# A change to a kernel

A Trainium2 kernel in Tile for eight cores. Each change is traced through the code before it is run; then its result is given, and at the end why.

## The inputs

From the reference program:

~~~python
D_MODEL = 2048
BATCH = 1
SEQ = 512
DEPTH = 1
CTX_LEN = 256
GRID_W = 64
D_MIX = D_MODEL
GLA_HEADS = 4
GLA_DK = 128
GLA_DV = 256
GLA_KW = GLA_HEADS * GLA_DK
GLA_VW = GLA_HEADS * GLA_DV
GATE_RANK = 16
GATE_NORM = 16.0
CHUNK = 64
CONV_W = D_MIX - GLA_VW
CONV_K = 3
FFN_HIDDEN = -(-8 * D_MODEL // (3 * 256)) * 256
IN_COLS = 2 * GLA_KW + 2 * GLA_VW + 2 * GATE_RANK + 3 * CONV_W
EPS = 1e-6
kernel_name = "hymba_style_gla_shortconv_flow_block"
_drawn_inputs = setup_float32
def setup_float32(seed: int = 0) -> dict:
    key = jax.random.key(0)
    ks = jax.random.split(key, 24)
    nrm = lambda k, shape, s: jax.random.normal(k, shape, jnp.float32) * s
    D, L = D_MODEL, DEPTH
    return {
        "x": nrm(ks[0], (BATCH, SEQ, D), 1.0),
        "c": nrm(ks[1], (BATCH, D), 1.0),
        "ctx": nrm(ks[2], (BATCH, CTX_LEN, D), 1.0),
        "c_ctx": nrm(ks[3], (D,), 1.0),
        "w_mod": nrm(ks[4], (L, D, 6 * D), 0.5 * D ** -0.5),
        "b_mod": nrm(ks[5], (L, 6 * D), 0.01),
        "norm1_g": 1.0 + nrm(ks[6], (L, D), 0.05),
        "norm2_g": 1.0 + nrm(ks[7], (L, D), 0.05),
        "w_in": nrm(ks[8], (L, D, IN_COLS), D ** -0.5),
        "w_gate_f": nrm(ks[9], (L, GATE_RANK, GLA_KW), GATE_RANK ** -0.5),
        "b_gate_f": nrm(ks[10], (L, GLA_KW), 0.1),
        "w_gate_b": nrm(ks[11], (L, GATE_RANK, GLA_KW), GATE_RANK ** -0.5),
        "b_gate_b": nrm(ks[12], (L, GLA_KW), 0.1),
        "gla_norm_g": 1.0 + nrm(ks[13], (L, GLA_DV), 0.05),
        "conv_w": nrm(ks[14], (L, CONV_K, CONV_W), CONV_K ** -0.5),
        "w_out": nrm(ks[15], (L, D_MIX, D), D_MIX ** -0.5),
        "w_ffn_gate": nrm(ks[16], (L, D, FFN_HIDDEN), D ** -0.5),
        "w_ffn_up": nrm(ks[17], (L, D, FFN_HIDDEN), D ** -0.5),
        "w_ffn_down": nrm(ks[18], (L, FFN_HIDDEN, D), FFN_HIDDEN ** -0.5),
        "final_g": 1.0 + nrm(ks[19], (D,), 0.05),
    }
def setup_float32(seed=0):
    import zlib
    import numpy as np
    out = dict(_drawn_inputs(seed))
    spreads = {}
    factors = {'ctx': 3.25,
     'c_ctx': 4.959,
     'b_mod': 3.826,
     'norm2_g': 3.762,
     'w_gate_f': 3.641,
     'b_gate_f': 8.0,
     'w_gate_b': 3.18,
     'b_gate_b': 8.0,
     'gla_norm_g': 7.403}
    for name, (base, spread) in spreads.items():
        noise = np.random.default_rng([zlib.crc32(name.encode()), seed]).standard_normal(out[name].shape)
        drawn = base * np.exp(spread * noise) if base else spread * noise
        out[name] = __import__('jax').numpy.asarray(drawn.astype(out[name].dtype))
    for name, factor in factors.items():
        out[name] = (out[name] * factor).astype(out[name].dtype)
    return out
def setup_inputs():
    return {k: jnp.asarray(v).astype(jnp.bfloat16) for k, v in setup_float32(0).items()}
~~~

## The kernel

This version passes the check below. Parts that the changes do not touch are left out, as marked.

~~~python
import concourse.bass as bass
from concourse import mybir
AX = ("core_a", "core_b", "hbm")
G = [list(range(8))]
ACT = mybir.ActivationFunctionType
ALU = mybir.AluOpType
BF = mybir.dt.bfloat16
F32 = mybir.dt.float32
D = 2048
EPS = 1e-6
def input_shard_spec():
    return {
        "norm1_g": (None, AX),
        "norm2_g": (None, AX),
        "w_gate_f": (None, None, ("core_a", "core_b")),
        "b_gate_f": (None, ("core_a", "core_b")),
        "w_gate_b": (None, None, ("core_a", "core_b")),
        "b_gate_b": (None, ("core_a", "core_b")),
        "gla_norm_g": (None, "hbm"),
        "conv_w": (None, None, AX),
        "w_out": (None, None, AX),
        "w_ffn_down": (None, None, AX),
        "final_g": (AX,),
    }
def kernel(tc, ins, outs):
    nc = tc.nc
    V, S, T, GP, SP = nc.vector, nc.scalar, nc.tensor, nc.gpsimd, nc.sync
    KB = 1024
    pid = SP.partition_id()
    pidg = GP.partition_id()
    from contextlib import ExitStack
    with ExitStack() as es:
        ar = es.enter_context(tc.sbuf_pool(name="arena", bufs=1))
        ps = es.enter_context(tc.psum_pool(name="psum", bufs=8))
        region = {"M": [172 * KB, 195 * KB], "E": [195 * KB, 208 * KB - 32], "L": [195 * KB, 208 * KB - 32],
                  "C": [164 * KB, 172 * KB], "A": [122 * KB, 148 * KB]}
        placed = {}
        def at(off, shape, dt, name, bufs=None):
            return ar.tile(shape, dt, name=name, tag=name, offset=off, bufs=bufs)
        def sb(shape, dt, name, bufs=1, r="M"):
            if name not in placed:
                n = 1
                for v_ in shape[1:]:
                    n *= v_
                n *= 4 if dt == F32 else 2
                n = (n + 31) // 32 * 32 * bufs
                placed[name] = region[r][0]
                region[r][0] += n
                assert region[r][0] <= region[r][1], (name, r, region)
            return at(placed[name], shape, dt, name, bufs)
        def pt(shape, dt=F32, name="ps"):
            return ps.tile(shape, dt, name=name, tag="ps")
        x_d = ins["x"].rearrange("o (t p) d -> p (o t) d", p=128)
        ctx_d = ins["ctx"].rearrange("o (t p) d -> p (o t) d", p=128)
        wm_d = ins["w_mod"].rearrange("o (k p) (g c) -> p (o k) g c", p=128, g=6)
        wi_d = ins["w_in"].rearrange("o (k p) c -> p (o k) c", p=128)
        wo_d = ins["w_out"].rearrange("o (k p) c -> p (o k) c", p=128)
        wg_d = ins["w_ffn_gate"].rearrange("o (k p) c -> p (o k) c", p=128)
        wu_d = ins["w_ffn_up"].rearrange("o (k p) c -> p (o k) c", p=128)
        wd_d = ins["w_ffn_down"].rearrange("o (k p) c -> p (o k) c", p=128)
        out_d = outs[0].rearrange("o (t p) d -> p (o t) d", p=128)
        hist = []
        pe_last = [None]
        def pe(i):
            if pe_last[0] is not None:
                dep(i, pe_last[0])
            pe_last[0] = i
            return i
        def mm_(*a, **k):
            return pe(T.matmul(*a, **k))
        def tr_(*a, **k):
            return pe(T.transpose(*a, **k))
        def dep(after, before, sync=False):
            c = mybir.DependencyClass.Sync if sync else mybir.DependencyClass.NoSync
            r = mybir.DependencyReason.DATA if sync else mybir.DependencyReason.SCHED_ONLY
            tc.add_manual_dep(after.ins, before.ins.name, mybir.DependencyInfo(c, r), reason="order by hand")
        win = [6]
        def ld(out, in_, after=None):
            i = SP.dma_start(out=out, in_=in_)
            if len(hist) >= win[0]:
                dep(i, hist[-win[0]], True)
            if after is not None:
                dep(i, after, True)
            hist.append(i)
            return i
        S.preload_act_table_set("natural_log_exp_and_others")
        wA = at(24 * KB, [128, 16, 2, 256], BF, "wA")
        xr = at(40 * KB, [96, D], BF, "xr")
        def load_wA(k0, k1):
            for k in range(k0, k1, 4):
                for g in range(2):
                    SP.dma_start(out=wA[:, k : k + 4, g, :], in_=wm_d[:, k : k + 4, g, bass.ds(pid * 256, 256)])
        SP.dma_start(out=xr[0:64, :], in_=ins["x"].rearrange("o t d -> (o t) d")[bass.ds(pid * 64, 64), :])
        SP.dma_start(out=xr[64:96, :], in_=ins["ctx"].rearrange("o t d -> (o t) d")[bass.ds(pid * 32, 32), :])
        load_wA(0, 8)
        crow = sb([32, 128], BF, "crow")
        SP.dma_start(out=crow[0:16, :], in_=ins["c"].rearrange("o (k q) -> (o k) q", q=128))
        SP.dma_start(out=crow[16:32, :], in_=ins["c_ctx"].rearrange("(k q) -> k q", q=128))
        vrow = sb([22, 128], BF, "vrow")
        SP.dma_start(out=vrow[0:12, :], in_=ins["b_mod"].rearrange("o (g c) -> (o g) c", g=6)[:, bass.ds(pid * 256, 256)])
        load_wA(8, 16)
        w_in = {}
        wlr = at(72 * KB, [128, 16, 32], BF, "wlr")
        hcol = (pid // 2) * 128
        def load_in(name, off, col, after=None):
            w_in[name] = at(off, [128, 16, 128], BF, "w_" + name)
            for k in range(0, 16, 4):
                ld(w_in[name][:, k : k + 4, :], wi_d[:, k : k + 4, bass.ds(col, 128)], after=after)
        ident = sb([128, 128], BF, "ident")
        identf = sb([128, 128], F32, "identf")
        GP.memset(identf[:], 0.0)
        GP.affine_select(out=identf[:], in_=identf[:], compare_op=ALU.not_equal, fill=1.0, base=0,
                         pattern=[[-1, 128]], channel_multiplier=1)
        GP.tensor_copy(ident[:], identf[:])
        epsc = sb([128, 1], F32, "epsc")
        GP.memset(epsc[:], EPS)
        def rsqrt(o, i, tmp, scale=1.0):
            S.activation(tmp, i, ACT.Ln, scale=scale, bias=epsc[0 : i.shape[0], :])
            S.activation(o, tmp, ACT.Exp, scale=-0.5)
        GP.dma_start(out=vrow[12:14, :], in_=ins["norm1_g"].rearrange("o (i q) -> (o i) q", q=128))
        GP.dma_start(out=vrow[14:16, :], in_=ins["norm2_g"].rearrange("o (i q) -> (o i) q", q=128))
        GP.dma_start(out=vrow[16:17, :], in_=ins["b_gate_f"][:, :])
        GP.dma_start(out=vrow[17:18, :], in_=ins["b_gate_b"][:, :])
        GP.dma_start(out=vrow[18:19, :], in_=ins["gla_norm_g"][:, :])
        GP.dma_start(out=vrow[19:22, :], in_=ins["conv_w"].rearrange("o j c -> (o j) c"))
        wgt = sb([32, 2, 128], BF, "wgt")
        V.memset(wgt[:], 0.0)
        GP.dma_start(out=wgt[0:16, 0, :], in_=ins["w_gate_f"].rearrange("o r c -> (o r) c"))
        GP.dma_start(out=wgt[16:32, 1, :], in_=ins["w_gate_b"].rearrange("o r c -> (o r) c"))
# ... lines 130 to 132 left out
        GP.affine_select(out=maskf[:], in_=maskf[:], compare_op=ALU.is_ge, fill=0.0, base=0,
                         pattern=[[1, 128]], channel_multiplier=-1)
        GP.memset(maskf[0:64, 64:128], 0.0)
        GP.memset(maskb[:], 1.0)
        GP.affine_select(out=maskb[:], in_=maskb[:], compare_op=ALU.is_ge, fill=0.0, base=0,
                         pattern=[[-1, 128]], channel_multiplier=1)
# ... lines 139 to 148 left out
        GP.affine_select(out=sel4[:], in_=sel4[:], compare_op=ALU.is_ge, fill=0.0, base=0,
                         pattern=[[-2, 4]], channel_multiplier=1)
        GP.affine_select(out=sel4[:], in_=sel4[:], compare_op=ALU.is_ge, fill=0.0, base=1,
                         pattern=[[2, 4]], channel_multiplier=-1)
        bsel = sb([4, 4, 128], BF, "bsel", r="E")
        GP.memset(bsel[:], 1.0)
        GP.affine_select(out=bsel[:], in_=bsel[:], compare_op=ALU.is_equal, fill=0.0, base=0,
                         pattern=[[-1, 4], [0, 128]], channel_multiplier=1)
# ... lines 157 to 164 left out
        hm = at(104 * KB, [128, 16, 64], BF, "hm")
        hmc = at(106 * KB, [128, 16, 32], BF, "hmc")
# ... lines 167 to 198 left out
        for k in range(16):
            for g in range(2):
                for i in range(2):
                    mm_(pm[g][i][:], lhsT=wA[:, k, g, i * 128 : i * 128 + 128], rhs=csT[:, :, k],
                             start=k == 0, stop=k == 15)
        ab = sb([128, 2, 2, 2], F32, "ab")
        for i in range(2):
            V.tensor_scalar(ab[:, i, 0, :], pm[1][i][:], bsc1[:, i : i + 1], vec[:, 12 + i : 13 + i], ALU.add, ALU.mult)
            abl = V.tensor_scalar(ab[:, i, 1, :], pm[0][i][:], vec[:, i : i + 1], None, ALU.add)
        aball = sb([128, 8, 2, 2, 2], F32, "aball")
        ld(wlr[:], wi_d[:, :, 3072:3104], after=abl)
        load_in("v", 68 * KB, pid * 128 + 1024, after=abl)
        load_in("k", 73 * KB, hcol + 512)
        load_in("q", 77 * KB, hcol)
        load_in("g", 81 * KB, pid * 128 + 2048)
        win[0] = 4
        load_in("cc", 85 * KB, pid * 128 + 4128)
        load_in("cx", 89 * KB, pid * 128 + 5152)
        load_in("cb", 93 * KB, pid * 128 + 3104)
        xown = sb([128, 4, 256], BF, "xown", r="E")
        ld(xown[:], x_d[:, :, bass.ds(pid * 256, 256)])
        rows = sb([1, 2, 256], BF, "rows")
        ld(rows[:, 0, :], ins["b_mod"][:, bass.ds(pid * 256 + 5 * D, 256)])
        ld(rows[:, 1, :], ins["final_g"].rearrange("(o c) -> o c", o=1))
        wm3 = at(0, [128, 16, 3, 256], BF, "wm3")
        for g in range(3):
            for k in range(0, 16, 4):
                ld(wm3[:, k : k + 4, g, :], wm_d[:, k : k + 4, 2 + g, bass.ds(pid * 256, 256)])
        with tc.collective(replica_groups=G, shared_outs=[hx[:], aball[:]], sems=3) as cc:
            n = [cc.remote_dma_broadcast_einops(hx[:, :, half * 8 : half * 8 + 8, :], hm[:, half * 8 : half * 8 + 8, :],
                                                remote_sem=cc.sems[half], repeat="R p k t -> S p R k t")
                 for half in range(2)]
            na = cc.remote_dma_broadcast_einops(aball[:].rearrange("p r i k w -> p r (i k w)"),
                                                ab[:].rearrange("p i k w -> p (i k w)"),
                                                remote_sem=cc.sems[2], repeat="R p f -> S p R f")
            for half in range(2):
                cc.wait_inc(cc.sems[half], n[half], acquire=[hx[:, :, half * 8 : half * 8 + 8, :]])
            cc.wait_inc(cc.sems[2], na, acquire=[aball[:]])
        def vec_of(kind, w, t):
            return aball[:].rearrange("p r i k w -> p (r i) k w")[:, :, kind, w].unsqueeze(2).to_broadcast([128, 16, t])
        wla = at(108 * KB, [128, 2, 16, 32], BF, "wla")
        b16 = at(110 * KB, [128, 2, 16], BF, "b16")
        for w in range(2):
            GP.tensor_tensor(wla[:, w], wlr[:], vec_of(0, w, 32), ALU.mult)
            GP.tensor_copy(b16[:, w, :], aball[:].rearrange("p r i k w -> p (r i) k w")[:, :, 1, w])
        lown = sb([32, 96], BF, "lown")
        lT = sb([32, 8, 96], BF, "lT", r="A")
        hT = at(44 * KB, [128, 16, 768], BF, "hT")
        def relayout(w, src, c0, n):
            for k in range(16):
                R, i = divmod(k, 2)
                o = hT[:, k, c0 : c0 + n].rearrange("p (r t) -> p r t", r=8)
                a_, b_ = aball[:, R, i, 0, w : w + 1], aball[:, R, i, 1, w : w + 1]
                if k % 3 == 2:
                    S.activation(o, src[:, :, k, :], ACT.Identity, scale=a_, bias=b_)
                else:
                    V.tensor_scalar(o, src[:, :, k, :], a_, b_, ALU.mult, ALU.add)
        pw = pt([128, 512])
        for i in range(14):
            mm_(pw[:], lhsT=ident[:], rhs=hm[:, 0:8, :], start=True, stop=True)
        relayout(0, hx, 0, 512)
        v_sb = sb([128, 6, 128], BF, "v_sb", r="A")
        def proj_v(p, t0, ts):
            for t in ts:
                for k in range(16):
                    mm_(p[:, t, :], lhsT=hT[:, k, (t0 + t) * 128 : (t0 + t) * 128 + 128], rhs=w_in["v"][:, k, :],
                        start=t == 0 and k == 0, stop=k == 15, skip_group_check=True)
        def proj(name, c0, n):
            p = pt([128, n])
            for k in range(16):
                mm_(p[:], lhsT=w_in[name][:, k, :], rhs=hT[:, k, c0 : c0 + n], start=k == 0, stop=k == 15)
            return p
        pvx = pt([128, 4, 128])
        proj_v(pvx, 0, [0, 1, 2, 3])
        S.copy(v_sb[:, 0:4, :], pvx[:])
        pl = pt([32, 98])
        for w, (src, c0, c1) in enumerate(((hm, 0, 64), (hmc, 64, 96))):
            for k in range(16):
                mm_(pl[:, c0:c1], lhsT=wla[:, w, k, :], rhs=src[:, k, :], start=w == 0 and k == 0, stop=k == 15,
                    skip_group_check=True)
        for k in range(16):
            mm_(pl[:, 96:98], lhsT=wlr[:, k, :], rhs=b16[:, :, k], start=False, stop=k == 15, skip_group_check=True)
        nlb = sb([32, 2], F32, "nlb")
        V.tensor_scalar_mul(nlb[:], pl[:, 96:98], -1.0)
        V.tensor_scalar(lown[:, 0:64], pl[:, 0:64], -1.0, nlb[:, 0:1], ALU.mult, ALU.add)
        V.tensor_scalar(lown[:, 64:96], pl[:, 64:96], -1.0, nlb[:, 1:2], ALU.mult, ALU.add)
        with tc.collective(replica_groups=G, shared_outs=[hc[:], lT[:]], sems=2) as cc:
            n1 = cc.remote_dma_broadcast_einops(hc[:], hmc[:], remote_sem=cc.sems[1], repeat="R p k t -> S p R k t")
            n0 = cc.remote_dma_broadcast_einops(lT[:], lown[:], remote_sem=cc.sems[0], repeat="R p f -> S p R f")
            cc.wait_inc(cc.sems[1], n1, acquire=[hc[:]])
            cc.wait_inc(cc.sems[0], n0, acquire=[lT[:]])
        wout = at(148 * KB, [128, 16, 256], BF, "wout")
        for k in range(0, 16, 4):
            ld(wout[:, k : k + 4, :], wo_d[:, k : k + 4, :])
        wgm = at(24 * KB, [128, 16, 640], BF, "wgm")
        wum = at(0, [128, 16, 640], BF, "wum")
        wgx = at(20 * KB, [128, 16, 128], BF, "wgx")
        wux = at(76 * KB, [128, 16, 128], BF, "wux")
        def load_ffn(dst, src, c0, c1, k0=0, k1=16, after=None):
            win[0] = 3 if c0 == 0 else 2
            for k in range(k0, k1, 4):
                ld(dst[:, k : k + 4, c0:c1], src[:, k : k + 4, bass.ds(pid * 640 + c0, c1 - c0)], after=after)
        win[0] = 3
        load_ffn(wgm, wg_d, 0, 256)
        load_ffn(wgm, wg_d, 256, 640, 0, 8)
        def exch(cc, items, order=None):
            k = len(items)
            n = [None] * k
            for i in order or list(range(k)) + [~i for i in range(k)]:
                dst, src, pat = items[i] if i >= 0 else items[~i]
                if i >= 0:
                    n[i] = cc.remote_dma_broadcast_einops(dst, src, remote_sem=cc.sems[i], repeat=pat or "R p f -> S p R f")
                else:
                    cc.wait_inc(cc.sems[~i], n[~i], acquire=[dst])
        fq = []
        def fill_proj(name, evict):
            hold = []
            def step(k):
                if k == 0:
                    hold.append(pt([128, 512]))
                mm_(hold[0][:], lhsT=w_in[name][:, k, :], rhs=hT[:, k, 0:512], start=k == 0, stop=k == 15)
                if k == 15:
                    evict(hold[0])
            fq.extend((lambda k=k: step(k)) for k in range(16))
        def fill(n):
            for _ in range(min(n, len(fq))):
                fq.pop(0)()
        SEG = [(0, 512), (512, 256)]
        gla = [dict() for _ in range(2)]
        for d in range(2):
# ... lines 329 to 331 left out
            gla[d]["dec"] = sb([128, 12], F32, f"dec{d}")
        def softplus():
            last = None
            for d in range(2):
                for seg in (1, 0):
                    c0, n = SEG[seg]
                    p = pt([128, n])
                    mm_(p[:], lhsT=wgt[:, d, :], rhs=lT[:, :, 0:64] if seg == 0 else lT[:, :, 64:96], start=True, stop=True)
                    last = S.activation(gla[d]["nla"][:, c0 : c0 + n], p[:], ACT.Softplus, bias=nbg[:, d : d + 1])
                    V.tensor_tensor_scan(gla[d]["cum"][:, c0 : c0 + n], smask[:, 0:n], gla[d]["nla"][:, c0 : c0 + n], 0.0,
                                         ALU.mult, ALU.add)
            dep(S.preload_act_table_set("natural_log_exp_and_others"), last, True)
        def gates():
            for d in range(2):
                g = gla[d]
                cu = g["cum"][:].rearrange("p (c t) -> p c t", t=64)
                ddc = g["dd"][:].rearrange("p (c t) -> p c t", t=64)
                last = cu[:, :, 63:64]
                S.activation(g["dec"][:], last.rearrange("p c o -> p (c o)"), ACT.Exp, scale=-1.0 / 16)
                base = (100 + 11 * d + (3 if d == 0 else 6)) * KB
                if d == 0:
                    V.tensor_tensor(ddc, cu, last.to_broadcast([128, 12, 64]), ALU.subtract)
                    src = g["cum"]
                else:
                    V.tensor_tensor(g["dd"][:], g["cum"][:], g["nla"][:], ALU.subtract)
                    V.tensor_tensor(g["nla"][:, 0:512].rearrange("p (c t) -> p c t", t=64),
                                    last[:, 0:8, :].to_broadcast([128, 8, 64]), ddc[:, 0:8, :], ALU.subtract)
                    src = g["nla"]
                g["ekd"] = at(base, [128, 768], BF, f"ekd{d}")
                g["ek"] = at(base + 1536, [128, 512], BF, f"ek{d}")
                S.activation(g["ekd"][:], g["dd"][:], ACT.Exp, scale=(1.0 if d == 0 else -1.0) / 16)
                S.activation(g["eq"][:], src[:, 0:512], ACT.Exp, scale=-1.0 / 16)
                S.activation(g["ek"][:], src[:, 0:512], ACT.Exp, scale=1.0 / 16)
        kT = sb([128, 768], BF, "kT", r="A")
        qT = sb([128, 512], BF, "qT", r="A")
        qe = [sb([128, 512], BF, f"qe{d}", r="A") for d in range(2)]
        ke = [sb([128, 512], BF, f"ke{d}", r="A") for d in range(2)]
        kd = [sb([128, 768], BF, f"kd{d}", r="A") for d in range(2)]
        kdt = [sb([128, 6, 128], BF, f"kdt{d}", r="A") for d in range(2)]
        sprev = [sb([128, 8, 128], BF, f"sprev{d}", r="A") for d in range(2)]
        scm = [sb([128, 4, 128], BF, f"scm{d}", r="A") for d in range(2)]
        dsp = [[None] * 12 for _ in range(2)]
        def k_evict(seg, p):
            c0, n = SEG[seg]
            sl = slice(c0, c0 + n)
            S.copy(kT[:, sl], p[:])
            for d in range(2):
                V.tensor_mul(kd[d][:, sl], kT[:, sl], gla[d]["ekd"][:, sl])
                if seg == 0:
                    V.tensor_mul(ke[d][:], kT[:, sl], gla[d]["ek"][:, 0:512])
        def k_states(seg, gap):
            c0, n = SEG[seg]
            nt = n // 128
            t0 = c0 // 128
            dp = [[pt([128, 4, 128]) for _ in range(2)]] * 2 if seg == 1 else [None, None]
            def turn(d):
                pk = pt([128, nt, 128], BF)
                for t in range(nt):
                    tr_(pk[:, t, :], kd[d][:, c0 + t * 128 : c0 + t * 128 + 128], ident[:])
                (V.tensor_copy if seg == 1 and d == 0 else S.copy)(kdt[d][:, t0 : t0 + nt, :], pk[:])
            def outer(d):
                if dp[d] is None:
                    dp[d] = [pt([128, 4, 128]) for _ in range(2)]
                o = 2 * d if seg == 1 else 0
                for t in range(nt):
                    for e in range(2):
                        b = e * 64
                        dsp[d][c0 // 64 + 2 * t + e] = dp[d][e][:, o + t, :]
                        mm_(dp[d][e][:, o + t, :], lhsT=kdt[d][b : b + 64, t0 + t, :],
                            rhs=v_sb[b : b + 64, t0 + t, :], start=True, stop=True)
            turn(0)
            fill(gap)
            turn(1)
            outer(0)
            fill(gap)
            outer(1)
        state = [None, None]
        seqs = ([8, 9, 10, 11] + list(range(8)), [11, 10, 9, 8] + list(range(7, -1, -1)))
        def recur(steps):
            for n in steps:
                for d in range(2):
                    c = seqs[d][n]
                    st = state[d]
                    if n >= 4:
                        S.copy(sprev[d][:, c, :], st[:])
                    if n == 11:
                        continue
                    new = sb([128, 128], F32, f"st{d}", bufs=3, r="A")
                    if st is None:
                        V.tensor_copy(new[:], dsp[d][c])
                    else:
                        V.scalar_tensor_tensor(new[:], st[:], gla[d]["dec"][:, c : c + 1], dsp[d][c], ALU.mult, ALU.add)
                    state[d] = new
        pkx = proj("k", 0, 512)
        relayout(1, hc, 512, 256)
        softplus()
        gates()
        pq = proj("q", 0, 512)
        pvc = pt([128, 2, 128])
        proj_v(pvc, 4, [0, 1])
        S.copy(v_sb[:, 4:6, :], pvc[:])
        pkc = proj("k", 512, 256)
        k_evict(1, pkc)
        k_evict(0, pkx)
        S.mul(qT[:], pq[:], 128 ** -0.5)
        for d in range(2):
            V.tensor_mul(qe[d][:], qT[:], gla[d]["eq"][:])
        pg = proj("g", 0, 512)
        gs = sb([128, 512], BF, "gs", r="C")
        silu = S.activation(gs[:], pg[:], ACT.Silu)
        dep(S.preload_act_table_set("natural_log_exp_and_others"), silu, True)
        ccs = sb([128, 512], F32, "ge", r="C")
        up = sb([128, 8, 66], F32, "up", r="C")
        yv = sb([128, 8, 64], F32, "yv", r="C")
        yc = [sb([128, 256], BF, f"yc{h}", r="E") for h in range(2)]
        GP.memset(up[:], 0.0)
        done = {}
        def ev_cx(p):
            V.tensor_mul(up[:, :, 1:65], p[:].rearrange("p (r w) -> p r w", w=64), ccs[:].rearrange("p (r w) -> p r w", w=64))
            S.mul(yv[:], up[:, :, 1:65], vec[:, 20:21])
            V.scalar_tensor_tensor(yv[:], up[:, :, 0:64], vec[:, 19:20], yv[:], ALU.mult, ALU.add)
            V.scalar_tensor_tensor(yv[:], up[:, :, 2:66], vec[:, 21:22], yv[:], ALU.mult, ALU.add)
        def ev_cb(p):
            for h in range(2):
                done["yc"] = V.tensor_mul(yc[h][:], p[:, h * 256 : h * 256 + 256],
                                          yv[:].rearrange("p r w -> p (r w)")[:, h * 256 : h * 256 + 256])
        fill_proj("cc", lambda p: S.copy(ccs[:], p[:]))
        fill_proj("cx", ev_cx)
        fill_proj("cb", ev_cb)
        k_states(1, 3)
        recur(range(0, 4))
# ... lines 463 to 476 left out
        for d in range(2):
            for t in range(4):
                mm_(po[:, t * 128 : t * 128 + 128], lhsT=v_sb[:, t, :], rhs=scm[d][:, t, :], start=first, stop=False,
                    skip_group_check=True)
                first = False
        for n in range(8):
            for d in range(2):
                c = n if d == 0 else 7 - n
                mm_(po[:, c * 64 : c * 64 + 64], lhsT=sprev[d][:, c, :], rhs=qe[d][:, c * 64 : c * 64 + 64],
                    start=False, stop=n == 7 and d == 1, skip_group_check=True)
        osq = sb([128, 512], BF, "osq", r="E")
        S.activation(osq[:], po[:], ACT.Square)
        og = [sb([128, 256], BF, f"og{h}", r="E") for h in range(2)]
        for h in range(2):
            V.scalar_tensor_tensor(og[h][:], po[:, h * 256 : h * 256 + 256], vec[:, 18:19],
                                   gs[:, h * 256 : h * 256 + 256], ALU.mult, ALU.mult)
        fill(4)
        pss = pt([1, 512])
        mm_(pss[:], lhsT=onesb[:, 0:1], rhs=osq[:], start=True, stop=True)
        oss = sb([1, 512], F32, "oss", r="E")
        S.copy(oss[:], pss[:])
        mo = [at((156 + 4 * h) * KB, [128, 8, 256], BF, f"mo{h}") for h in range(2)]
        oss8 = sb([8, 512], F32, "oss8")
        xT = at(81 * KB, [128, 2, 512], BF, "xT")
        for i in range(2):
            p = pt([128, 512], BF)
            for t in range(4):
                tr_(p[:, t * 128 : t * 128 + 128], xown[:, t, i * 128 : i * 128 + 128], ident[:])
            V.tensor_copy(xT[:, i, :], p[:])
        fill(99)
        sh2a = sb([128, 8, 2], F32, "sh2a")
        sh2o = sb([128, 2], F32, "sh2o")
        mc = [at((68 + 4 * h) * KB, [128, 8, 256], BF, f"mc{h}") for h in range(2)]
        pr = pt([128, 6])
        pw = pt([128, 512])
        def warm(n):
            for _ in range(n):
                mm_(pw[:], lhsT=ident[:], rhs=xT[:, 0, :], start=True, stop=True)
        def gemv(g):
            for i in range(2):
                for k in range(16):
                    mm_(pr[:, g * 2 + i : g * 2 + i + 1], lhsT=wm3[:, k, g, i * 128 : i * 128 + 128],
                        rhs=csT[:, 0, k : k + 1], start=k == 0, stop=k == 15)
                    if k % 8 == 7 and g != 1:
                        warm(1)
        gemv(1)
        V.tensor_add(sh2o[:], pr[:, 2:4], vec[:, 6:8])
        with tc.collective(replica_groups=G, shared_outs=[t[:] for t in mo + mc + [oss8]], sems=5) as cc:
            exch(cc, [(mo[0][:], og[0][:], None), (oss8[:], oss[:], "R p f -> S (R p) f"), (mo[1][:], og[1][:], None),
                      (mc[0][:], yc[0][:], None), (mc[1][:], yc[1][:], None)],
                 [0, 1, 2, 3, 4, ~1, ~0, ~2, ~3, ~4])
        p4 = pt([4, 512])
        mm_(p4[:], lhsT=sel4[:], rhs=oss8[:], start=True, stop=True)
        r4 = at(100 * KB, [4, 512], BF, "r4")
        r4f = at(105 * KB, [4, 512], F32, "r4f")
        rsqrt(r4[:], p4[:], r4f[:])
        warm(2)
        gemv(0)
        rb = at(101 * KB, [128, 2, 4, 256], BF, "rb")
        for h in range(2):
            for j in range(2):
                p = pt([128, 2, 256])
                for e in range(2):
                    mm_(p[:, e, :], lhsT=bsel[:, 2 * j + e, :], rhs=r4[:, h * 256 : h * 256 + 256], start=True, stop=True)
                (S.copy if j == 0 else V.tensor_copy)(rb[:, h, 2 * j : 2 * j + 2, :], p[:])
        warm(2)
        gemv(2)
# ... lines 544 to 547 left out
        V.tensor_mul(s2[:], s2[:], vec[:, 14:16])
        load_ffn(wgm, wg_d, 256, 640, 8, 16, after=done["yc"])
        load_ffn(wum, wu_d, 0, 256)
        wgt2 = at(164 * KB, [128, 16, 256], BF, "wgt2")
        for k in range(0, 16, 4):
            ld(wgt2[:, k : k + 4, :], wm_d[:, k : k + 4, 5, bass.ds(pid * 256, 256)])
        xn = [sb([128, 2, 256], F32, f"xn{h}") for h in range(2)]
        mm = [sb([128, 2, 256], BF, f"mm{h}") for h in range(2)]
# ... lines 556 to 559 left out
        for h in range(2):
            for R in range(8):
                V.tensor_mul(mo[h][:, R, :], mo[h][:, R, :], rb[:, h, R // 2, :])
        xsq = {}
        for h in range(2):
            hs = slice(h * 256, h * 256 + 256)
            pmix = [pt([128, 256]) for _ in range(2)]
            for c, src in ((8, mc[h]), (0, mo[h])):
                for i in range(2):
                    for R in range(8):
                        mm_(pmix[i][:], lhsT=wout[:, c + R, i * 128 : i * 128 + 128], rhs=src[:, R, :],
                            start=c == 8 and R == 0, stop=c == 0 and R == 7)
            for i in range(2):
                V.scalar_tensor_tensor(xn[h][:, i, :], pmix[i][:], gt1[:, i : i + 1], xT[:, i, hs], ALU.mult, ALU.add)
                done["mm", h] = S.mul(mm[h][:, i, :], xn[h][:, i, :], s2[:, i : i + 1])
            for i in range(2):
                xsq[h, i] = at(107 * KB + 512 * (2 * h + i), [128, 256], BF, f"xsq{h}{i}")
                S.activation(xsq[h, i][:], xn[h][:, i, :], ACT.Square)
        def sums(h):
            p1 = pt([1, 256])
            for i in range(2):
                mm_(p1[:], lhsT=onesb[:, 0:1], rhs=xsq[h, i][:], start=i == 0, stop=i == 1)
            S.copy(ssr[h][:], p1[:])
        gt2b = sb([128, 256], F32, "gt2b")
        fgb = sb([128, 256], F32, "fgb")
        xtok = at(148 * KB, [128, 4, 256], F32, "xtok")
        def xtok_of(h):
            for t in range(2 * h, 2 * h + 2):
                p = pt([128, 256])
                for i in range(2):
                    tr_(p[:, i * 128 : i * 128 + 128], xn[t // 2][:, i, (t % 2) * 128 : (t % 2) * 128 + 128], identf[:])
                S.copy(xtok[:, t, :], p[:])
        def late_small():
            p = pt([128, 256])
            for k in range(16):
                mm_(p[:], lhsT=csT[:, 0, k : k + 1].to_broadcast([128, 128]), rhs=wgt2[:, k, :], start=k == 0, stop=False)
            mm_(p[:], lhsT=onesb[0:1, :], rhs=rows[:, 0, :], start=False, stop=True)
            S.copy(gt2b[:], p[:])
            p = pt([128, 256])
            mm_(p[:], lhsT=onesb[0:1, :], rhs=rows[:, 1, :], start=True, stop=True)
            S.copy(fgb[:], p[:])
# ... lines 601 to 604 left out
        with tc.collective(replica_groups=G, shared_outs=[t[:] for t in ss8 + [sh2a]] + [t[:, :, :, 0:256] for t in mall],
                           sems=5) as cc:
# ... lines 607 to 613 left out
        load_ffn(wum, wu_d, 256, 640, after=done["mm", 1])
# ... lines 615 to 622 left out
        def make_r2(h):
            p = pt([128, 256])
            mm_(p[:], lhsT=ones8[:], rhs=ss8[h][:], start=True, stop=True)
            rsqrt(r2[h][:], p[:], r2[h][:])
            half = bass.ds((pidg % 2) * 128, 128)
            GP.tensor_copy(h2t[h][:, :, 0:128], mall[h][:].rearrange("p r i t -> p (r i) t")[:, :, half])
            GP.tensor_copy(h2t[h][:, :, 128:129].rearrange("p (r i) o -> p r (i o)", i=2), sh2a[:])
            GP.tensor_copy(r2t[h][:], r2[h][:, half])
# ... lines 631 to 635 left out
        def glu(o, pg_, pu_, n, r):
            bi = sb([128, 2], F32, "bi", bufs=2, r="L")
            V.tensor_copy(bi[:, 0:1], pg_[:, n : n + 1])
            tg = sb([128, 256], F32, "y", bufs=4, r="L")
            V.tensor_mul(tg[:, 0:n], pg_[:, 0:n], r)
            sg = sb([128, 256], BF, "sg", bufs=3, r="L")
            silus.append(S.activation(sg[:, 0:n], tg[:, 0:n], ACT.Silu, bias=bi[:, 0:1]))
            V.tensor_copy(bi[:, 1:2], pu_[:, n : n + 1])
            tu = sb([128, 256], F32, "y", bufs=4, r="L")
            V.tensor_mul(tu[:, 0:n], pu_[:, 0:n], r)
            V.scalar_tensor_tensor(o, tu[:, 0:n], bi[:, 1:2], sg[:, 0:n], ALU.add, ALU.mult)
        def ffn_mm(h, j):
            pr_ = []
            for w in (wgm, wum):
                p = pt([128, 257])
                for k in range(16):
                    mm_(p[:], lhsT=w[:, k, j * 128 : j * 128 + 128], rhs=mall[h][:, k // 2, k % 2, 0:257], start=k == 0,
                             stop=k == 15)
                pr_.append(p)
            return pr_
        def ffn_glu(h, j, pr_):
            glu(acto[h][:, j, :], pr_[0], pr_[1], 256, r2[h][:])
        def ffn_up(h, j):
            ffn_glu(h, j, ffn_mm(h, j))
        def ffn_tail(h):
            pr_ = []
            for w in (wgx, wux):
                p = pt([128, 129])
                for k in range(16):
                    mm_(p[:], lhsT=w[:, k, :], rhs=h2t[h][:, k, :], start=k == 0, stop=k == 15)
                pr_.append(p)
            glu(actt[h][:], pr_[0], pr_[1], 128, r2t[h][:])
# ... lines 668 to 680 left out
        with tc.collective(replica_groups=G, shared_outs=[t[:] for t in acta + actx], sems=6) as cc:
# ... lines 682 to 708 left out
        with tc.collective(replica_groups=G, shared_outs=[t[:] for t in yall], sems=4) as cc:
# ... lines 710 to 728 left out
~~~

## The check

Each version is built for the chip and then run in the instruction-level simulator with its race detector on. The run must end, and the outputs must be finite and agree with the reference within bounds. A version can fail by a data race, a semaphore race, a deadlock, NaN or inf, wrong values, a read of memory that it has not written, or a refusal by the build. The simulator fills memory that was never written with NaN and refuses most reads of bytes that still belong to an earlier tile. Tile gives a tile its slot at its first write; tiles of one tag take their slots in the order in which the code first writes them, while other ready work may be reordered; a deadlock over slots is found when the kernel is built.

## Change 1, to the kernel above

~~~diff
--- before.py
+++ after.py
@@ -10,6 +10,8 @@
 EPS = 1e-6
 def input_shard_spec():
     return {
+        "x": (None, AX, None),
+        "ctx": (None, AX, None),
         "norm1_g": (None, AX),
         "norm2_g": (None, AX),
         "w_gate_f": (None, None, ("core_a", "core_b")),
@@ -26,8 +28,8 @@
     nc = tc.nc
     V, S, T, GP, SP = nc.vector, nc.scalar, nc.tensor, nc.gpsimd, nc.sync
     KB = 1024
-    pid = SP.partition_id()
     pidg = GP.partition_id()
+    pidv = V.partition_id()
     from contextlib import ExitStack
     with ExitStack() as es:
         ar = es.enter_context(tc.sbuf_pool(name="arena", bufs=1))
@@ -50,8 +52,6 @@
             return at(placed[name], shape, dt, name, bufs)
         def pt(shape, dt=F32, name="ps"):
             return ps.tile(shape, dt, name=name, tag="ps")
-        x_d = ins["x"].rearrange("o (t p) d -> p (o t) d", p=128)
-        ctx_d = ins["ctx"].rearrange("o (t p) d -> p (o t) d", p=128)
         wm_d = ins["w_mod"].rearrange("o (k p) (g c) -> p (o k) g c", p=128, g=6)
         wi_d = ins["w_in"].rearrange("o (k p) c -> p (o k) c", p=128)
         wo_d = ins["w_out"].rearrange("o (k p) c -> p (o k) c", p=128)
@@ -90,17 +90,19 @@
             for k in range(k0, k1, 4):
                 for g in range(2):
                     SP.dma_start(out=wA[:, k : k + 4, g, :], in_=wm_d[:, k : k + 4, g, bass.ds(pid * 256, 256)])
-        SP.dma_start(out=xr[0:64, :], in_=ins["x"].rearrange("o t d -> (o t) d")[bass.ds(pid * 64, 64), :])
-        SP.dma_start(out=xr[64:96, :], in_=ins["ctx"].rearrange("o t d -> (o t) d")[bass.ds(pid * 32, 32), :])
-        load_wA(0, 8)
+        SP.dma_start(out=xr[0:64, :], in_=ins["x"].rearrange("o t d -> (o t) d"))
+        SP.dma_start(out=xr[64:96, :], in_=ins["ctx"].rearrange("o t d -> (o t) d"))
         crow = sb([32, 128], BF, "crow")
         SP.dma_start(out=crow[0:16, :], in_=ins["c"].rearrange("o (k q) -> (o k) q", q=128))
         SP.dma_start(out=crow[16:32, :], in_=ins["c_ctx"].rearrange("(k q) -> k q", q=128))
+        wlr = at(72 * KB, [128, 16, 32], BF, "wlr")
+        SP.dma_start(out=wlr[:], in_=wi_d[:, :, 3072:3104])
+        pid = SP.partition_id()
+        load_wA(0, 8)
         vrow = sb([22, 128], BF, "vrow")
         SP.dma_start(out=vrow[0:12, :], in_=ins["b_mod"].rearrange("o (g c) -> (o g) c", g=6)[:, bass.ds(pid * 256, 256)])
         load_wA(8, 16)
         w_in = {}
-        wlr = at(72 * KB, [128, 16, 32], BF, "wlr")
         hcol = (pid // 2) * 128
         def load_in(name, off, col, after=None):
             w_in[name] = at(off, [128, 16, 128], BF, "w_" + name)
@@ -206,17 +208,13 @@
             V.tensor_scalar(ab[:, i, 0, :], pm[1][i][:], bsc1[:, i : i + 1], vec[:, 12 + i : 13 + i], ALU.add, ALU.mult)
             abl = V.tensor_scalar(ab[:, i, 1, :], pm[0][i][:], vec[:, i : i + 1], None, ALU.add)
         aball = sb([128, 8, 2, 2, 2], F32, "aball")
-        ld(wlr[:], wi_d[:, :, 3072:3104], after=abl)
-        load_in("v", 68 * KB, pid * 128 + 1024, after=abl)
-        load_in("k", 73 * KB, hcol + 512)
-        load_in("q", 77 * KB, hcol)
+        load_in("kq", 73 * KB, hcol + (pid % 2) * 512, after=abl)
+        load_in("v", 68 * KB, pid * 128 + 1024)
         load_in("g", 81 * KB, pid * 128 + 2048)
         win[0] = 4
         load_in("cc", 85 * KB, pid * 128 + 4128)
         load_in("cx", 89 * KB, pid * 128 + 5152)
         load_in("cb", 93 * KB, pid * 128 + 3104)
-        xown = sb([128, 4, 256], BF, "xown", r="E")
-        ld(xown[:], x_d[:, :, bass.ds(pid * 256, 256)])
         rows = sb([1, 2, 256], BF, "rows")
         ld(rows[:, 0, :], ins["b_mod"][:, bass.ds(pid * 256 + 5 * D, 256)])
         ld(rows[:, 1, :], ins["final_g"].rearrange("(o c) -> o c", o=1))
@@ -239,8 +237,8 @@
         wla = at(108 * KB, [128, 2, 16, 32], BF, "wla")
         b16 = at(110 * KB, [128, 2, 16], BF, "b16")
         for w in range(2):
-            GP.tensor_tensor(wla[:, w], wlr[:], vec_of(0, w, 32), ALU.mult)
-            GP.tensor_copy(b16[:, w, :], aball[:].rearrange("p r i k w -> p (r i) k w")[:, :, 1, w])
+            V.tensor_tensor(wla[:, w], wlr[:], vec_of(0, w, 32), ALU.mult)
+            V.tensor_copy(b16[:, w, :], aball[:].rearrange("p r i k w -> p (r i) k w")[:, :, 1, w])
         lown = sb([32, 96], BF, "lown")
         lT = sb([32, 8, 96], BF, "lT", r="A")
         hT = at(44 * KB, [128, 16, 768], BF, "hT")
@@ -249,13 +247,26 @@
                 R, i = divmod(k, 2)
                 o = hT[:, k, c0 : c0 + n].rearrange("p (r t) -> p r t", r=8)
                 a_, b_ = aball[:, R, i, 0, w : w + 1], aball[:, R, i, 1, w : w + 1]
-                if k % 3 == 2:
+                if k == 15 and w == 0:
+                    GP.tensor_scalar(o, src[:, :, k, :], a_, b_, ALU.mult, ALU.add)
+                elif k % 3 == 2:
                     S.activation(o, src[:, :, k, :], ACT.Identity, scale=a_, bias=b_)
                 else:
                     V.tensor_scalar(o, src[:, :, k, :], a_, b_, ALU.mult, ALU.add)
         pw = pt([128, 512])
-        for i in range(14):
+        for i in range(12):
             mm_(pw[:], lhsT=ident[:], rhs=hm[:, 0:8, :], start=True, stop=True)
+        pl = pt([32, 98])
+        for w, (src, c0, c1) in enumerate(((hm, 0, 64), (hmc, 64, 96))):
+            for k in range(16):
+                mm_(pl[:, c0:c1], lhsT=wla[:, w, k, :], rhs=src[:, k, :], start=w == 0 and k == 0, stop=k == 15,
+                    skip_group_check=True)
+        for k in range(16):
+            mm_(pl[:, 96:98], lhsT=wlr[:, k, :], rhs=b16[:, :, k], start=False, stop=k == 15, skip_group_check=True)
+        nlb = sb([32, 2], F32, "nlb")
+        V.tensor_scalar_mul(nlb[:], pl[:, 96:98], -1.0)
+        V.tensor_scalar(lown[:, 0:64], pl[:, 0:64], -1.0, nlb[:, 0:1], ALU.mult, ALU.add)
+        V.tensor_scalar(lown[:, 64:96], pl[:, 64:96], -1.0, nlb[:, 1:2], ALU.mult, ALU.add)
         relayout(0, hx, 0, 512)
         v_sb = sb([128, 6, 128], BF, "v_sb", r="A")
         def proj_v(p, t0, ts):
@@ -268,28 +279,11 @@
             for k in range(16):
                 mm_(p[:], lhsT=w_in[name][:, k, :], rhs=hT[:, k, c0 : c0 + n], start=k == 0, stop=k == 15)
             return p
-        pvx = pt([128, 4, 128])
-        proj_v(pvx, 0, [0, 1, 2, 3])
-        S.copy(v_sb[:, 0:4, :], pvx[:])
-        pl = pt([32, 98])
-        for w, (src, c0, c1) in enumerate(((hm, 0, 64), (hmc, 64, 96))):
-            for k in range(16):
-                mm_(pl[:, c0:c1], lhsT=wla[:, w, k, :], rhs=src[:, k, :], start=w == 0 and k == 0, stop=k == 15,
-                    skip_group_check=True)
-        for k in range(16):
-            mm_(pl[:, 96:98], lhsT=wlr[:, k, :], rhs=b16[:, :, k], start=False, stop=k == 15, skip_group_check=True)
-        nlb = sb([32, 2], F32, "nlb")
-        V.tensor_scalar_mul(nlb[:], pl[:, 96:98], -1.0)
-        V.tensor_scalar(lown[:, 0:64], pl[:, 0:64], -1.0, nlb[:, 0:1], ALU.mult, ALU.add)
-        V.tensor_scalar(lown[:, 64:96], pl[:, 64:96], -1.0, nlb[:, 1:2], ALU.mult, ALU.add)
         with tc.collective(replica_groups=G, shared_outs=[hc[:], lT[:]], sems=2) as cc:
+            n0 = cc.remote_dma_broadcast_einops(lT[:], lown[:], remote_sem=cc.sems[0], repeat="R p f -> S p R f")
             n1 = cc.remote_dma_broadcast_einops(hc[:], hmc[:], remote_sem=cc.sems[1], repeat="R p k t -> S p R k t")
-            n0 = cc.remote_dma_broadcast_einops(lT[:], lown[:], remote_sem=cc.sems[0], repeat="R p f -> S p R f")
+            cc.wait_inc(cc.sems[0], n0, acquire=[lT[:]])
             cc.wait_inc(cc.sems[1], n1, acquire=[hc[:]])
-            cc.wait_inc(cc.sems[0], n0, acquire=[lT[:]])
-        wout = at(148 * KB, [128, 16, 256], BF, "wout")
-        for k in range(0, 16, 4):
-            ld(wout[:, k : k + 4, :], wo_d[:, k : k + 4, :])
         wgm = at(24 * KB, [128, 16, 640], BF, "wgm")
         wum = at(0, [128, 16, 640], BF, "wum")
         wgx = at(20 * KB, [128, 16, 128], BF, "wgx")
@@ -298,6 +292,9 @@
             win[0] = 3 if c0 == 0 else 2
             for k in range(k0, k1, 4):
                 ld(dst[:, k : k + 4, c0:c1], src[:, k : k + 4, bass.ds(pid * 640 + c0, c1 - c0)], after=after)
+        wout = at(148 * KB, [128, 16, 256], BF, "wout")
+        for k in range(0, 16, 4):
+            ld(wout[:, k : k + 4, :], wo_d[:, k : k + 4, :])
         win[0] = 3
         load_ffn(wgm, wg_d, 0, 256)
         load_ffn(wgm, wg_d, 256, 640, 0, 8)
@@ -362,8 +359,6 @@
                 S.activation(g["ekd"][:], g["dd"][:], ACT.Exp, scale=(1.0 if d == 0 else -1.0) / 16)
                 S.activation(g["eq"][:], src[:, 0:512], ACT.Exp, scale=-1.0 / 16)
                 S.activation(g["ek"][:], src[:, 0:512], ACT.Exp, scale=1.0 / 16)
-        kT = sb([128, 768], BF, "kT", r="A")
-        qT = sb([128, 512], BF, "qT", r="A")
         qe = [sb([128, 512], BF, f"qe{d}", r="A") for d in range(2)]
         ke = [sb([128, 512], BF, f"ke{d}", r="A") for d in range(2)]
         kd = [sb([128, 768], BF, f"kd{d}", r="A") for d in range(2)]
@@ -371,14 +366,17 @@
         sprev = [sb([128, 8, 128], BF, f"sprev{d}", r="A") for d in range(2)]
         scm = [sb([128, 4, 128], BF, f"scm{d}", r="A") for d in range(2)]
         dsp = [[None] * 12 for _ in range(2)]
-        def k_evict(seg, p):
+        def k_evict(seg, src):
             c0, n = SEG[seg]
             sl = slice(c0, c0 + n)
-            S.copy(kT[:, sl], p[:])
+            k_ = src[:, bass.ds((pidv // 2) * 2 + 1, 1), :].rearrange("p o t -> p (o t)")
             for d in range(2):
-                V.tensor_mul(kd[d][:, sl], kT[:, sl], gla[d]["ekd"][:, sl])
-                if seg == 0:
-                    V.tensor_mul(ke[d][:], kT[:, sl], gla[d]["ek"][:, 0:512])
+                V.tensor_mul(kd[d][:, sl], k_, gla[d]["ekd"][:, sl])
+            if seg == 0:
+                q_ = src[:, bass.ds((pidv // 2) * 2, 1), :].rearrange("p o t -> p (o t)")
+                for d in range(2):
+                    V.tensor_mul(ke[d][:], k_, gla[d]["ek"][:, 0:512])
+                    V.scalar_tensor_tensor(qe[d][:], q_, 128 ** -0.5, gla[d]["eq"][:], ALU.mult, ALU.mult)
         def k_states(seg, gap):
             c0, n = SEG[seg]
             nt = n // 128
@@ -422,24 +420,37 @@
                     else:
                         V.scalar_tensor_tensor(new[:], st[:], gla[d]["dec"][:, c : c + 1], dsp[d][c], ALU.mult, ALU.add)
                     state[d] = new
-        pkx = proj("k", 0, 512)
+        kqo = at(97 * KB, [128, 768], BF, "kqo")
+        kqx = at(148 * KB, [128, 8, 512], BF, "kqx")
+        kqc = at(77 * KB, [128, 8, 256], BF, "kqc")
+        xown = sb([64, 8, 256], BF, "xown", r="A")
+        S.copy(kqo[:, 0:512], proj("kq", 0, 512)[:])
+        softplus()
+        pvx = pt([128, 4, 128])
+        proj_v(pvx, 0, [0, 1])
         relayout(1, hc, 512, 256)
-        softplus()
+        S.copy(kqo[:, 512:768], proj("kq", 512, 256)[:])
+        with tc.collective(replica_groups=G, shared_outs=[kqx[:], kqc[:], xown[:]], sems=3) as cc:
+            n = [cc.remote_dma_broadcast_einops(kqx[:], kqo[:, 0:512], remote_sem=cc.sems[0], repeat="R p f -> S p R f"),
+                 cc.remote_dma_broadcast_einops(kqc[:], kqo[:, 512:768], remote_sem=cc.sems[1], repeat="R p f -> S p R f"),
+                 cc.remote_dma_broadcast_einops(xown[:], xr[0:64, :], remote_sem=cc.sems[2],
+                                                rearrange="R p (S f) -> S p R f")]
+            for i, dst in enumerate((kqx, kqc, xown)):
+                cc.wait_inc(cc.sems[i], n[i], acquire=[dst[:]])
         gates()
-        pq = proj("q", 0, 512)
+        proj_v(pvx, 0, [2, 3])
+        S.copy(v_sb[:, 0:4, :], pvx[:])
         pvc = pt([128, 2, 128])
         proj_v(pvc, 4, [0, 1])
         S.copy(v_sb[:, 4:6, :], pvc[:])
-        pkc = proj("k", 512, 256)
-        k_evict(1, pkc)
-        k_evict(0, pkx)
-        S.mul(qT[:], pq[:], 128 ** -0.5)
-        for d in range(2):
-            V.tensor_mul(qe[d][:], qT[:], gla[d]["eq"][:])
-        pg = proj("g", 0, 512)
+        k_evict(1, kqc)
+        k_evict(0, kqx)
         gs = sb([128, 512], BF, "gs", r="C")
-        silu = S.activation(gs[:], pg[:], ACT.Silu)
-        dep(S.preload_act_table_set("natural_log_exp_and_others"), silu, True)
+        def ev_g(p):
+            silu = S.activation(gs[:], p[:], ACT.Silu)
+            dep(S.preload_act_table_set("natural_log_exp_and_others"), silu, True)
+        fill_proj("g", ev_g)
+        fill(16)
         ccs = sb([128, 512], F32, "ge", r="C")
         up = sb([128, 8, 66], F32, "up", r="C")
         yv = sb([128, 8, 64], F32, "yv", r="C")
@@ -497,11 +508,14 @@
         S.copy(oss[:], pss[:])
         mo = [at((156 + 4 * h) * KB, [128, 8, 256], BF, f"mo{h}") for h in range(2)]
         oss8 = sb([8, 512], F32, "oss8")
+        with tc.collective(replica_groups=G, shared_outs=[t[:] for t in mo + [oss8]], sems=3) as cc:
+            exch(cc, [(mo[0][:], og[0][:], None), (oss8[:], oss[:], "R p f -> S (R p) f"), (mo[1][:], og[1][:], None)],
+                 [0, 1, 2, ~1, ~0, ~2])
         xT = at(81 * KB, [128, 2, 512], BF, "xT")
         for i in range(2):
             p = pt([128, 512], BF)
-            for t in range(4):
-                tr_(p[:, t * 128 : t * 128 + 128], xown[:, t, i * 128 : i * 128 + 128], ident[:])
+            for R in range(8):
+                tr_(p[:, R * 64 : R * 64 + 64], xown[:, R, i * 128 : i * 128 + 128], ident[0:64, 0:64])
             V.tensor_copy(xT[:, i, :], p[:])
         fill(99)
         sh2a = sb([128, 8, 2], F32, "sh2a")
@@ -521,10 +535,8 @@
                         warm(1)
         gemv(1)
         V.tensor_add(sh2o[:], pr[:, 2:4], vec[:, 6:8])
-        with tc.collective(replica_groups=G, shared_outs=[t[:] for t in mo + mc + [oss8]], sems=5) as cc:
-            exch(cc, [(mo[0][:], og[0][:], None), (oss8[:], oss[:], "R p f -> S (R p) f"), (mo[1][:], og[1][:], None),
-                      (mc[0][:], yc[0][:], None), (mc[1][:], yc[1][:], None)],
-                 [0, 1, 2, 3, 4, ~1, ~0, ~2, ~3, ~4])
+        with tc.collective(replica_groups=G, shared_outs=[t[:] for t in mc], sems=2) as cc:
+            exch(cc, [(mc[0][:], yc[0][:], None), (mc[1][:], yc[1][:], None)])
         p4 = pt([4, 512])
         mm_(p4[:], lhsT=sel4[:], rhs=oss8[:], start=True, stop=True)
         r4 = at(100 * KB, [4, 512], BF, "r4")
@@ -564,11 +576,11 @@
         for h in range(2):
             hs = slice(h * 256, h * 256 + 256)
             pmix = [pt([128, 256]) for _ in range(2)]
-            for c, src in ((8, mc[h]), (0, mo[h])):
+            for c, src in ((0, mo[h]), (8, mc[h])):
                 for i in range(2):
                     for R in range(8):
                         mm_(pmix[i][:], lhsT=wout[:, c + R, i * 128 : i * 128 + 128], rhs=src[:, R, :],
-                            start=c == 8 and R == 0, stop=c == 0 and R == 7)
+                            start=c == 0 and R == 0, stop=c == 8 and R == 7)
             for i in range(2):
                 V.scalar_tensor_tensor(xn[h][:, i, :], pmix[i][:], gt1[:, i : i + 1], xT[:, i, hs], ALU.mult, ALU.add)
                 done["mm", h] = S.mul(mm[h][:, i, :], xn[h][:, i, :], s2[:, i : i + 1])
~~~

### Trace

**Step 1. The diff in order.**
- Shard spec: `x` and `ctx` arrive token-sharded. `x_d` and `ctx_d` go, and `xr` loads whole shards.
- `pid` is read later on SP, and `pidv` is new on V.
- `wlr` (72 KB) is loaded early.
- `w_kq` (73 KB) replaces `w_k` and `w_q`. The early `xown` load goes.
- `wla` and `b16` move from GP to V. `relayout(0)` puts k=15 on GP.
- `pl`, `nlb`, `lown` move before `relayout(0)`. The `lT`/`hc` sends swap order.
- `wout` (148 KB) loads move below `def load_ffn`, still ahead of the `wgm` loads.
- `kT` and `qT` go. `k_evict` reads gathered tiles through a dynamic index.
- New tiles: `kqo` (97 KB), `kqx` (148 KB), `kqc` (77 KB), `xown` (region A). A new collective has 3 semaphores and also reads `xr`.
- `g` goes through `fill_proj`. The `mo`/`oss8` exchange moves earlier and `mc` has its own. The `xT` transposes are 64 rows high. The `pmix` order is reversed.

**Step 2. Names and sharding.** The first uses of `pid` are in `load_wA(0, 8)` and the `vrow` load, both after `pid = SP.partition_id()`. `def load_wA` only looks the name up when called. `x` has 512/8 = 64 rows per core and `ctx` 256/8 = 32, which match `xr[0:64]` and `xr[64:96]`. `hcol` follows `pid`. No name is used unset.

**Step 3. Does the q/k split pick the right slices?** The column is `hcol + (pid % 2) * 512`. Core 0 gives 0 (q, head 0), core 1 gives 512 (k, head 0), core 6 gives 384 (q, head 3), and core 7 gives 896 (k, head 3). A core reads q from rank `(pidv // 2) * 2` and k from the next one: core 7 reads 6 and 7. The indices stay within 0..7. The scale `128 ** -0.5` has moved into the `scalar_tensor_tensor`, so the values agree.

**Step 4. Engine rules for moved work.** `GP.tensor_scalar` reads `hx` and `aball` and writes `hT`, all SBUF, so the Trainium skill's bar on GpSimd touching PSUM is not met. The V products of `wla` read two SBUF tensors starting at partition 0, so the different-quadrant hang the skill describes for VectorE does not arise. `k_evict` likewise starts at partition 0 throughout.

**Step 5. PSUM grouping of `pvx`.** `proj_v(pvx, 0, [0, 1])` sets start at t=0, k=0 only. The later call with `[2, 3]` never sets start. Columns 256..511 have clear bits after the first start over that bank, so their first matmul overwrites and the following ones add. `pvx` holds its own bank meanwhile. The `pl` group uses the same pattern, with one start. The reversed `pmix` starts at c=0, R=0 and stops at c=8, R=7, one group per tile.

**Step 6. Region A in bytes.** `lT` 1536, `v_sb` 1536, `qe` 2048, `ke` 2048, `kd` 3072, `kdt` 3072, `sprev` 4096, `scm` 2048, `xown` 8·256·2 = 4096, `st0` and `st1` 2·3·512 = 3072. The sum is 26624, and the region is 26·1024 = 26624. The assertion is `<=`, so the printed tiles fit exactly.

**Step 7. Does `xown` arrive correctly?** `R p (S f) -> S p R f` sends columns `S*256..` of each sender's 64 rows. `xown[:, R, i*128:...]` is 64 by 128, and its transpose fills tokens R·64..R·64+63 of `xT`; R=7 ends at 512. `ident[0:64, 0:64]` matches. Whether `xr` still holds raw x is decided in lines 157 to 164 and 167 to 198, which are left out.

**Step 8. Are the bytes of `xr` still its own?** `xr` is 40–44 KB. `wgm` is 24–44 KB, and its k=12..15 rows lie at 39–44 KB. `load_ffn(wgm, wg_d, 0, 256)` stands before the collective that reads `xr`. `wgm` must therefore wait for `xr`'s last reader. Does that reader need a `wgm` load? It needs `kqo`, `hT` and `w_kq`, whose loads are ahead in `hist`, so this wait alone makes no cycle. It only holds the `wgm` loads back.

**Step 9. The bytes of `kqx`.** `kqx` is 8·512·2 = 8 KB at 148 KB, so 148–156 KB. `wout` is 16·256·2 = 8 KB at 148 KB, the same bytes exactly. The code writes `wout` first, in `ld(wout[:, k : k + 4, :], ...)`. `kqx` is first written by the later collective.

Can `wout` go first? Its loads wait only on earlier `hist` entries (the `wm3` loads at `win[0] = 4`) and on whatever held the bytes before, which lies in left-out lines. Nothing printed ties them to `kqx`: there is no `after=`. So `wout` takes the slot.

When is it released? Its only printed reader is `mm_(pmix[i][:], lhsT=wout[:, c + R, ...], rhs=src[:, R, :], ...)`. These matmuls need `mo`, which needs `og`, then `po`, then `qe`, `kd` and `scm`. `qe` and `kd` are written in `k_evict(0, kqx)`, which reads `kqx`. So `kqx` waits for the release of `wout`, and `wout`'s readers wait for `kqx`.

**Step 10. Could the order invert?** The two tags differ, so the tag order does not bind them, and other ready work may be reordered. Were `kqx` first, `wout` could wait for `k_evict(0, kqx)`, the `wgm` loads would follow, and no cycle would stand. For that, the four `wout` loads would have to be unready until the second exchange. The `wm3` loads ahead of them depend on no `kqx` value in the printed lines. The PE chain in `pe()` also keeps `pmix` after the state work, so `wout` cannot be drained early.

**Step 11. Remaining places.** `kqc` at 77–81 KB takes the place of the dropped `w_q`; `wux` (76–80 KB) has its loads in left-out lines. `xT` at 81 KB follows `fill(16)`, which finishes `g`. The `mo` and `mc` exchanges use separate semaphores, each with its own wait.

**Step 12. Weighing.** The `wout`/`kqx` clash in step 9 is the serious finding: a slot cycle that the printed order leads into, met while the kernel is built. The `xr`/`wgm` overlap resolves by waiting. The residue of doubt is step 10's inverted order. The forecast is a deadlock over the slot at 148 KB.

Verdict before the run: it deadlocks (chance of passing: 21 in 100).

### Result

The version deadlocked.

~~~text
concourse.bass_interp.DeadlockException: Deadlock detected!
Tile kqx_501 (needed by I-606, InstRemoteDMABroadcastHostgenTriggerAnt from kernel.py::433) is waiting for a slot of tag 'kqx' (without tag= or offset=, a tile's tag is its name) of pool 'arena' (bufs=1); live tiles on the bytes of that tag's free slots: wout_467.
Tile wgm_463 (needed by I-472, InstDMACopy from kernel.py::79) is waiting for a slot of tag 'wgm' (without tag= or offset=, a tile's tag is its name) of pool 'arena' (bufs=1); live tiles on the bytes of that tag's free slots: xr_106.
If tiles on the same bytes must be live at the same time, give one of them other bytes, for example with offset= or a larger ring window.
Core 0, ins I-473, InstDMACopy from kernel.py::79 deadlocked waiting for instruction I-472, InstDMACopy from kernel.py::79 to start in instruction I-473
Core 0, ins I-474, InstDMACopy from kernel.py::79 deadlocked waiting for instruction I-473, InstDMACopy from kernel.py::79 to start in instruction I-474
Core 0, ins I-608, InstRemoteDMABroadcastHostgenTriggerAnt from kernel.py::434 deadlocked waiting for instruction I-606, InstRemoteDMABroadcastHostgenTriggerAnt from kernel.py::433 to complete in instruction I-608
Core 0, ins I-609, InstRemoteDMABroadcastHostgenTriggerAnt from kernel.py::435 deadlocked waiting for i
~~~

## Trying a fix

Step 9 found it: kqx_501, needed by I-606, waits for bytes held by live wout_467. wgm_463, waiting at I-472 for xr_106, is step 8's wait behind the same collective. The wout loads must follow k_evict(0, kqx), the last reader of kqx.

~~~diff
--- before.py
+++ after.py
@@ -293,7 +293,4 @@
             for k in range(k0, k1, 4):
                 ld(dst[:, k : k + 4, c0:c1], src[:, k : k + 4, bass.ds(pid * 640 + c0, c1 - c0)], after=after)
-        wout = at(148 * KB, [128, 16, 256], BF, "wout")
-        for k in range(0, 16, 4):
-            ld(wout[:, k : k + 4, :], wo_d[:, k : k + 4, :])
         win[0] = 3
         load_ffn(wgm, wg_d, 0, 256)
@@ -446,4 +443,7 @@
         k_evict(1, kqc)
         k_evict(0, kqx)
+        wout = at(148 * KB, [128, 16, 256], BF, "wout")
+        for k in range(0, 16, 4):
+            ld(wout[:, k : k + 4, :], wo_d[:, k : k + 4, :])
         gs = sb([128, 512], BF, "gs", r="C")
         def ev_g(p):
~~~

kqx now takes 148 to 156 KB first, and wout waits only for the products in k_evict. The collective can then finish, release xr and let wgm load. The wout loads now stand behind the wgm loads in hist, but none of those needs wout, so no cycle shows. The remaining risk is a hidden second fault: left-out lines may rewrite xr in place, or use the bytes of kqo or wux. Chance of passing: 77 in 100.

The patched version passed the check.

The pass confirms that moving the `wout` loads breaks the slot cycle; `wgm` kept its place. The patched version was not run on a chip. The patch cures the fault for the check and gives up the early `wout` load. The forecast's "waits only for the products in k_evict" is false: `load_ffn(wgm, wg_d, 256, 640, 0, 8)` leaves `win[0]` at 2, so `ld` also ties `wout` to earlier `wgm` loads. The "must follow" is too strict as well: the message also offers other bytes for one of the two tiles.

## Why change 1 failed

The deciding rule comes in part from the statement of the check and the message: a tile takes its bytes at its first write and holds them until its last use has finished, for `wout` here until its readers finish. Before the change no `kqx` existed. No printed tile that `wout`'s readers depended on had to be written to 148–156 KB after the `wout` loads, so the early loads were harmless. The next printed tile there, `xtok`, comes after the `pmix` matmuls.

On a chip. The build stops while the instructions are being ordered, so no program exists and nothing reaches a chip.

The trace in hindsight. The forecast of a deadlock was right, and by the true cause. Step 9 decided it.

Step 10's inverted order could not come about. The tag order does not bind the two tiles, but of tiles placed by offset that overlap, Tile keeps the first writes in program order, so later-ready `wout` loads would not have let `kqx` go first. The message shows `wout` live. Step 12's "residue of doubt" falls with it. Its "until the second exchange" is a miscount: the collective that writes `kqx` is the third printed one, after those of `hx`/`aball` and `hc`/`lT`.

Step 8's "this wait alone makes no cycle" holds, and the patched version bears it out: the first `wgm` loads still stand before the reader of `xr`, and the check passes. Step 12's "the `xr`/`wgm` overlap resolves by waiting" holds for that overlap by itself. In the failing version the wait could not end, since the reader of `xr` sat in the blocked collective.

Step 6's sum recounts to 26624. Steps 7 and 11 rested partly on left-out lines; the pass of the patched version showed no fault there.

To carry over. When a buffer is put by offset on the bytes of another tile, check whether that tile's first write stands earlier in the code, and whether any of its readers needs the buffer's data.
